# A change to a kernel

A Trainium2 kernel in raw Bass. Each change is traced through the code before it is run; then its result is given, and at the end why.

## The inputs

From the reference program:

~~~python
D_MODEL = 1024
BATCH = 1
SEQ = 1024
DEPTH = 2
GRID_W = 64
CTX_LEN = 256
N_EVEN = (DEPTH + 1) // 2
N_ODD = DEPTH // 2
D_FF = -(-(8 * D_MODEL) // (3 * 256)) * 256
NORM_EPS = 1e-6
D_HY = D_MODEL // 2
HY_ORDER = 2
HY_SHORT = 3
HY_EMB = 33
HY_BANDS = (HY_EMB - 1) // 2
HY_FILTER_ORDER = 64
HY_FAST_DECAY = 0.3
HY_SLOW_DECAY = 1.5
HY_TARGET = 1e-2
MLA_HEADS = 8
MLA_NOPE = 64
MLA_ROPE = 32
MLA_V = 64
MLA_Q_RANK = 384
MLA_KV_RANK = 256
MLA_SCALE = (MLA_NOPE + MLA_ROPE) ** -0.5
ROPE_AXIS = MLA_ROPE // 2
ROPE_BASE = 10000.0
Q_BLOCK = 128
EVEN_IN = (HY_ORDER + 1) * D_HY + MLA_Q_RANK + MLA_KV_RANK + MLA_ROPE
EVEN_MIX = D_HY + MLA_HEADS * MLA_V
D_RNN = 1280
RG_BLOCKS = 10
RG_BW = D_RNN // RG_BLOCKS
RG_CONV = 4
RG_C = 8.0
kernel_name = 'hybrid_hyena_mla_rglru_flow_block'
~~~

The reference program's inputs, by name, type and shape:

~~~text
x: float32 [1, 1024, 1024]
c: float32 [1, 1024]
ctx: float32 [1, 256, 1024]
c_ctx: float32 [1024]
ada_w: float32 [2, 1024, 6144]
ada_b: float32 [2, 6144]
norm1_g: float32 [2, 1024]
norm2_g: float32 [2, 1024]
ffn_w_in: float32 [2, 1024, 5632]
ffn_w_out: float32 [2, 2816, 1024]
ev_w_in: float32 [1, 1024, 2208]
hy_short_w: float32 [1, 3, 1536]
hy_short_b: float32 [1, 1536]
hy_w1: float32 [1, 33, 64]
hy_b1: float32 [1, 64]
hy_w2: float32 [1, 64, 64]
hy_b2: float32 [1, 64]
hy_w3: float32 [1, 64, 1024]
hy_freq: float32 [1, 64]
hy_bias: float32 [1, 2, 512]
mla_q_norm_g: float32 [1, 384]
mla_w_uq: float32 [1, 384, 768]
mla_kv_norm_g: float32 [1, 256]
mla_w_ukv: float32 [1, 256, 1024]
mla_qk_g_q: float32 [1, 96]
mla_qk_g_k: float32 [1, 96]
ev_w_out: float32 [1, 1024, 1024]
rg_w_in: float32 [1, 1024, 2560]
rg_conv_w: float32 [1, 4, 1280]
rg_conv_b: float32 [1, 1280]
rg_w_a: float32 [1, 2, 10, 128, 128]
rg_b_a: float32 [1, 2, 1280]
rg_w_x: float32 [1, 2, 10, 128, 128]
rg_b_x: float32 [1, 2, 1280]
rg_lambda: float32 [1, 2, 1280]
rg_w_out: float32 [1, 1280, 1024]
~~~

## The kernel

This version passes the check below. Parts that the changes do not touch are left out, as marked.

~~~python
import math
from contextlib import ExitStack, contextmanager
import numpy as np
import concourse.bass as bass
from concourse import mybir
F32 = mybir.dt.float32
F32R = mybir.dt.float32r
ACT = mybir.ActivationFunctionType
ALU = mybir.AluOpType
AX_X = mybir.AxisListType.X
P = 128
D = 1024
# ... lines 13 to 36 left out
N_CTX, R_CTX, M_CTX = 384, 3, 2
ORDER_LAT = [0, 6, 1, 2, 3, 4, 5]
# ... lines 39 to 85 left out
class Steps:
    def __init__(self, eng, sem):
        self.eng, self.sem, self.n, self.extra = eng, sem, 0, 0
    def __call__(self, ins, lag=0):
        self.n += 1
        ins.then_inc(self.sem, 1)
        if self.n > lag:
            self.eng.wait_ge(self.sem, self.extra + (self.n - lag))
    def settle(self):
        self.eng.wait_ge(self.sem, self.extra + self.n)
    @contextmanager
    def loop(self, count, per):
        before = self.n
        with self.eng.Fori(0, count) as i:
            self.extra = i * per
            yield i
        assert self.n == before + per, (self.n - before, per)
        self.extra, self.n = 0, before + count * per
class Kernel:
    def __init__(self, nc, ctx, dram):
# ... lines 106 to 149 left out
        self.zt_full, self.zt_read = self.sem("y_ztf"), self.sem("y_ztr")
# ... lines 151 to 159 left out
    def stage_sem(self, name):
        made = self.nc.alloc_semaphore(name=name)
        self.past.append(made)
        return made
# ... lines 164 to 318 left out
class Stream:
# ... lines 320 to 346 left out
        mm.then_inc(self.sums, 1)
    def turn(self, k, e, n):
        e.wait_ge(self.read, n + 1)
        e.matmul(self.turned(k, n), self.row[n % 2][:, :], k.c["pick"][:, :], start=True, stop=True).then_inc(self.columns, 1)
    def copy(self, k, e, n):
        e.wait_ge(self.sums, n + 1)
        if n >= 2:
            e.wait_ge(self.columns, n - 1)
        e.activation(self.row[n % 2][:, :], self.sums_of(k, n), ACT.Copy).then_inc(self.read, 1)
    def scales(self, k, e, steps, n):
        mods = k.mods[:, :].rearrange("p (m w) -> p m w", w=2)
        gain = k.gains[:, n * KT:(n + 1) * KT]
        for who in range(2):
            shift = mods[:, 24 * n:24 * n + 8, who]
            scale = mods[:, 24 * n + 8:24 * n + 16, who]
            a, b = (k.coef[:, (n * 2 + who) * 16 + 8 * i:(n * 2 + who) * 16 + 8 * i + 8] for i in range(2))
            steps(e.scalar_tensor_tensor(out=a, in0=scale, scalar=1.0, in1=gain, op0=ALU.add, op1=ALU.mult))
            steps(e.tensor_copy(b, shift))
    def first_columns(self, k, e, steps):
        part = k.mods[:, :].rearrange("p (m w) -> p m w", w=2)[:, 0:ADA_FIRST, :]
        bias = k.ada_b[:, 0:ADA_FIRST].unsqueeze(2).to_broadcast([P, ADA_FIRST, 2])
        steps(e.tensor_tensor(part, part, bias, ALU.add))
        self.scales(k, e, steps, 0)
    def early_columns(self, k, e, steps):
        mods = k.mods[:, :].rearrange("p (m w) -> p m w", w=2)[:, ADA_FIRST:48]
        halves = k.c["late"][:, :].rearrange("p (c m h) -> p m c h", c=2, h=2)
        steps(e.tensor_tensor(mods, halves[:, :, :, 0], halves[:, :, :, 1], ALU.add))
        bias = k.ada_b[:, ADA_FIRST:48].unsqueeze(2).to_broadcast([P, ADA_EARLY, 2])
        steps(e.tensor_tensor(mods, mods, bias, ALU.add))
        self.scales(k, e, steps, 1)
    def late_columns(self, k, e):
        steps = Steps(e, self.column_steps)
        steps.n = EARLY_COLUMN_STEPS
        mods = k.mods[:, :].rearrange("p (m w) -> p m w", w=2)[:, 48:]
        halves = k.c["late"][:, :].rearrange("p (m h) -> p m h", h=2)
        for who, first, count in ((0, 0, LATE), (1, LATE, BOTH)):
            part = mods[:, 0:count, who]
            steps(e.tensor_tensor(part, halves[:, first:first + count, 0], halves[:, first:first + count, 1], ALU.add))
            steps(e.tensor_tensor(part, part, k.ada_b[:, 48:48 + count], ALU.add))
        for n, who, at in ((2, 0, 0), (2, 1, 0), (3, 0, 24)):
            a, b = (k.coef[:, (n * 2 + who) * 16 + 8 * i:(n * 2 + who) * 16 + 8 * i + 8] for i in range(2))
            steps(e.scalar_tensor_tensor(out=a, in0=mods[:, at + 8:at + 16, who], scalar=1.0,
                                         in1=k.gains[:, n * KT:(n + 1) * KT], op0=ALU.add, op1=ALU.mult))
            steps(e.tensor_copy(b, mods[:, at:at + 8, who]))
def butterfly_lat(e, steps, x, y, t):
    def add(o, a, b, lag=0):
        steps(e.tensor_tensor(o, a, b, ALU.add), lag)
    def sub(o, a, b, lag=0):
        steps(e.tensor_tensor(o, a, b, ALU.subtract), lag)
    def fma(o, a, c, b, op=ALU.add, lag=0):
        steps(e.scalar_tensor_tensor(out=o, in0=a, scalar=c, in1=b, op0=ALU.mult, op1=op), lag)
    def scale(o, a, c, lag=0):
        steps(e.tensor_scalar(o, a, c, None, ALU.mult), lag)
    add(t[:, 0:2], x[:, 0:2], x[:, 6:8], 1)
    sub(t[:, 2:4], x[:, 0:2], x[:, 6:8], 1)
    add(t[:, 4:6], t[:, 0:2], x[:, 3:5], 2)
    add(t[:, 6], x[:, 2], x[:, 5], 2)
    sub(t[:, 7:9], t[:, 0:2], x[:, 3:5], 2)
    sub(t[:, 9], x[:, 2], x[:, 5], 1)
    add(t[:, 0], t[:, 5], t[:, 6], 1)
    sub(t[:, 1], t[:, 5], t[:, 6], 1)
    add(y[:, 0], t[:, 4], t[:, 0], 2)
    fma(y[:, 8], t[:, 0], -0.5, t[:, 4], lag=2)
    scale(y[:, 9], t[:, 1], -S3, 3)
    sub(t[:, 5], t[:, 8], t[:, 9], 4)
    add(t[:, 6], t[:, 8], t[:, 9], 1)
    sub(y[:, 1], t[:, 7], t[:, 5], 2)
    fma(y[:, 4], t[:, 5], 0.5, t[:, 7], lag=2)
    scale(y[:, 5], t[:, 6], -S3, 3)
    sub(t[:, 0], x[:, 2], x[:, 4], 1)
    add(t[:, 1], t[:, 3], x[:, 5], 1)
    sub(y[:, 6], t[:, 2], t[:, 0], 2)
    fma(t[:, 4], t[:, 0], 0.5, t[:, 2], lag=2)
    sub(y[:, 7], x[:, 3], t[:, 1], 2)
    fma(t[:, 5], t[:, 1], 0.5, x[:, 3], lag=2)
    sub(t[:, 6], t[:, 3], x[:, 5], 2)
    add(t[:, 7], x[:, 2], x[:, 4], 1)
    fma(y[:, 2], t[:, 6], S3, t[:, 4], lag=2)
    fma(y[:, 10], t[:, 6], -S3, t[:, 4], lag=2)
    fma(y[:, 3], t[:, 7], -S3, t[:, 5], ALU.subtract, 3)
    fma(y[:, 11], t[:, 7], S3, t[:, 5], ALU.subtract)
def butterfly_ctx(e, steps, x, y):
    steps(e.tensor_tensor(y[:, 0], x[:, 0], x[:, 1], ALU.add))
    steps(e.scalar_tensor_tensor(out=y[:, 1], in0=x[:, 1], scalar=-0.5, in1=x[:, 0], op0=ALU.mult, op1=ALU.add))
    steps(e.tensor_scalar(y[:, 2], x[:, 1], -S3, None, ALU.mult))
SPREAD_LAT = {0: (0,), 6: (1,), 1: (2, 3), 2: (4, 5), 3: (6, 7), 4: (8, 9), 5: (10, 11)}
SPREAD_CTX = {0: (0,), 4: (1, 2)}
def forward(e, k, tab, xh, r, spread, re, im):
    c = TF[r]
    tile = [tab[:, (c + n) * P:(c + n + 1) * P] for n in range(2 if len(spread) == 1 else 3)]
    if len(spread) == 1:
        e.matmul(re, tile[0], xh[:, spread[0], :], start=True, stop=True)
        return e.matmul(im, tile[1], xh[:, spread[0], :], start=True, stop=True)
    a, b = (xh[:, n, :] for n in spread)
    e.matmul(re, tile[0], a, start=True, stop=False)
    e.matmul(re, tile[1], b, start=False, stop=True)
    e.matmul(im, tile[0], b, start=True, stop=False)
    return e.matmul(im, tile[2], a, start=False, stop=True)
def inverse(e, tab, ys, r, pos, ct, out):
    c = TI[r]
    re, im = (ys[:, 2 * pos + n, ct * P:(ct + 1) * P] for n in range(2))
    if r in (0, 6):
        e.matmul(out, re, tab[:, (c + 1) * P:(c + 2) * P], start=True, stop=False)
        return e.matmul(out, im, tab[:, c * P:(c + 1) * P], start=False, stop=True)
    e.matmul(out, re, tab[:, (c + 1) * P:(c + 3) * P], start=True, stop=False)
    return e.matmul(out, im, tab[:, c * P:(c + 2) * P], start=False, stop=True)
HALF_T = T // 2
HALF_CHUNKS = [(0, 512), (512, HALF_T - 512)]
def prologue(k):
    nc, d = k.nc, k.d
    Q = H0 + ADA_FIRST * WS
    zin = k.at("f_z", Q, [P, T])
    arg = k.at("f_arg", Q + 1280, [P, HALF_T])
    turns = k.at("f_turns", Q + 1920, [P, HALF_T])
    w12 = k.at("f_w12", Q + 2560, [P, 2 * HID_F])
    sines = k.sines = k.at("f_sines", SS0, [P, HALF_T])
    sq = k.at("sq_first", R0, [P, KT, T])
    ss = k.at("ss_first", R0 + KT * T, [P, T])
    ada = k.ada = Stream(k)
    norm = k.norm0 = Norm(k, 0, ss)
    names = ["gains", "ada_b", "hy_w", "hy_b", "g_lat", "rg_w", "rg_b", "rg_ba"]
    lam, sp = k.rg_lam, k.rg_sp
    x_landed, vectors_landed, others = (k.sem(n) for n in ("x_landed", "vectors_landed", "constants_landed"))
    decay_steps, acts, padded = k.sem("decay_steps"), k.sem("setup_acts"), k.sem("silu_padded")
    landed, mm_full, arg_ready, sin_ready = k.sem("f_landed"), k.sem("f_sums"), k.sem("f_arg"), k.sem("f_sin")
    steps_sem, silu_ready, ones_landed = k.sem("f_steps"), k.sem("silu_ready"), k.sem("ones_landed")
    x_sq, part_done, ss_ready, mods_read = k.sem("x_squares"), k.sem("x_part_sum"), k.sem("x_sum"), k.sem("mods_read")
    TWO_PI = 2.0 * math.pi
    C1 = 6.28125
    C2 = float(np.float32(TWO_PI - C1))
    C3 = float(np.float32(TWO_PI - C1 - C2))
    MAGIC = 1.5 * 2.0 ** 23
    PI = float(np.nextafter(np.float32(math.pi), np.float32(0)))
    w0 = PH["ev_in"].w0
    STATS_BEHIND, SPREAD_BEHIND = 9, 12
    with nc.Block() as block:
        @block.sync
        def _(e):
            e.dma_start(zin[0:EMB, :], d["filter_z"]).then_inc(landed, 16)
            e.dma_start(w12[0:EMB, 0:HID_F], d["hy_w1"]).then_inc(landed, 16)
            for c in range(2):
                rows = slice(64 * c, 64 * c + HID_F)
                e.dma_start(w12[rows, HID_F:2 * HID_F], d["hy_w2"]).then_inc(landed, 16)
                e.dma_start(k.mlp[rows, :], d["mlp"]).then_inc(landed, 16)
            e.dma_start(k.cc[:, :], d["cc"]).then_inc(vectors_landed, 16)
            e.dma_start(lam[:, :], d["rg_lam"]).then_inc(vectors_landed, 16)
            e.dma_start(k.c["pick"][:, :], d["pick"]).then_inc(vectors_landed, 16)
            e.dma_start(k.ones[:, :], d["ones"]).then_inc(ones_landed, 16)
            e.dma_start(k.ident[:, :], d["ident"]).then_inc(ones_landed, 16)
            e.dma_start(k.x[:, :, :], d["x"]).then_inc(x_landed, 16)
            ada.load_first(k, e, 0, 12)
            load_pair(k, e, w0)
            ada.load_first(k, e, 12, ADA_FIRST)
            for name in names:
                e.dma_start(k.c[name][:, :], d[name]).then_inc(others, 16)
            e.wait_ge(others, 16 * len(names))
        @block.tensor
        def _(e):
            for s in range(2):
                e.sem_inc(k.acc_free[s], 1)
                e.sem_inc(k.acc_full[s], 1)
            e.wait_ge(landed, 96)
            for half in range(2):
                for c, n in HALF_CHUNKS:
                    mm = e.matmul(k.acc[0][64 * half:64 * half + HID_F, c:c + n], w12[0:EMB, 0:HID_F],
                                  zin[0:EMB, half * HALF_T + c:half * HALF_T + c + n], start=True, stop=True)
            mm.then_inc(mm_full, 1)
# ... lines 514 to 534 left out
        def _(e):
            setup = Steps(e, decay_steps)
            steps = Steps(e, steps_sem)
# ... lines 538 to 605 left out
        def _(e):
# ... lines 607 to 612 left out
            e.sem_inc(k.sq_ready, KT)
            e.sem_inc(k.ss_done, KT)
# ... lines 615 to 635 left out
def even_in(k):
# ... lines 637 to 641 left out
    CH = D_HY // 2
# ... lines 643 to 656 left out
    xh_ready, spec_full, spec_read, spec_stored = k.sem("f_xh"), k.sem("f_spec"), k.sem("f_spec_read"), k.sem("f_stored")
# ... lines 658 to 676 left out
    with nc.Block() as block:
# ... lines 678 to 691 left out
        def _(e):
# ... lines 693 to 699 left out
            e.sem_inc(uc_free, 2)
# ... lines 701 to 703 left out
            for i in range(CONV):
# ... lines 705 to 707 left out
                e.sem_inc(uc_free, 1)
                if i % 3 == 0 and i:
                    e.wait_ge(xh_ready, 2 * (i // 3))
# ... lines 711 to 714 left out
        def _(e):
# ... lines 716 to 752 left out
            def spectrum(p, g):
# ... lines 754 to 759 left out
                e.wait_ge(xh_ready, 2 * p + (1 if part == "ctx" else 2))
# ... lines 761 to 767 left out
        def _(e):
# ... lines 769 to 782 left out
            for i in range(ITEMS):
# ... lines 784 to 791 left out
                elif i < CONV + LT:
                    if i == CONV:
                        e.wait_ge(hw_ready, NM * len(FILTER_PASSES))
                    if i == CONV + 2:
                        e.wait_ge(xh_ready, 2 * len(FILTER_PASSES))
# ... lines 797 to 809 left out
        def _(e):
            steps = Steps(e, steps_sem)
# ... lines 812 to 817 left out
            def butterflies(p):
# ... lines 819 to 825 left out
                butterfly_ctx(e, steps, hw[:, M_LAT:NT], xh_ctx)
                steps.settle()
                e.sem_inc(xh_ready, 1)
                butterfly_lat(e, steps, hw[:, 0:M_LAT], xh, spec[:, 0:10])
                e.sem_inc(xh_ready, 1)
            def row_sums(n):
# ... lines 832 to 840 left out
                e.sem_inc(early_used, 1)
            norm.apply(k, e)
            for i in range(ITEMS):
# ... lines 844 to 846 left out
                if i < CONV:
# ... lines 848 to 860 left out
                    e.sem_inc(done, 1)
# ... lines 862 to 870 left out
                if i + 2 == ITEMS:
                    ada.early_columns(k, e, Steps(e, ada.column_steps))
# ... lines 873 to 886 left out
def latents(k):
# ... lines 888 to 909 left out
    sin_landed, sq_ready, sq_added = k.stage_sem("m_sin"), k.stage_sem("m_sq"), k.stage_sem("m_sq_added")
# ... lines 911 to 914 left out
    sums, trq_full, trk_full = k.stage_sem("m_sums"), k.stage_sem("m_trq"), k.stage_sem("m_trk")
    ms, sd, banks_read, hss, hsd, tok = (k.stage_sem("m_" + n) for n in ("ms", "sd", "banks_read", "hss", "hsd", "tok"))
    q_out, k_out = k.stage_sem("m_q_out"), k.stage_sem("m_k_out")
    steps_sem = k.stage_sem("m_steps")
# ... lines 919 to 924 left out
    with nc.Block() as block:
# ... lines 926 to 1012 left out
        def _(e):
            steps = Steps(e, steps_sem)
# ... lines 1015 to 1064 left out
def attention(k):
# ... lines 1066 to 1081 left out
    hi_ready, lo_ready, edges = k.stage_sem("a_hi"), k.stage_sem("a_lo"), k.stage_sem("a_edges")
    s_full, mx_done, slot_full, slot_read = k.stage_sem("a_scores"), k.stage_sem("a_max"), k.stage_sem("a_slot"), k.stage_sem("a_slot_read")
    pv_done, ri_ready, att_done, sum_done = (k.stage_sem("a_" + n) for n in ("pv", "ri", "att", "psum"))
    ci_ready, ctx_done = k.stage_sem("a_ci"), k.stage_sem("a_ctx")
# ... lines 1086 to 1321 left out
                e.wait_ge(slot_full, slot + 1)
                e.activation(q_hi[h % 2][96:97, 256 * p:256 * (p + 1)], k.bank[96:97, slot_bank(slot), 0:256], ACT.Copy,
                             scale=-1.0).then_inc(slot_read, 1)
            def exps(u):
                slot, (q0, m) = unit_slot[u], queries(u % UNITS)
                e.wait_ge(slot_full, slot + 1)
                old = u - DEPTH
                if old >= 0 and old % UNITS < 20:
                    e.wait_ge(pv_done, old // UNITS * NT + old % UNITS // 2 + 1)
                    e.wait_ge(sum_done, add_of(old) + 1)
                elif old >= 0:
                    e.wait_ge(slot_full, ctx_slot[old // UNITS] + 1)
                e.activation(pT[:, u % DEPTH, 0:m], k.bank[:, slot_bank(slot), 0:m], ACT.Exp, scale=MLA_SCALE
                             ).then_inc(slot_read, 1)
            def context(h):
                slot = ctx_slot[h]
                e.wait_ge(slot_full, slot + 1)
                if h:
                    e.wait_ge(ctx_done, h)
                e.activation(ctx_raw[:, :], k.bank[:, slot_bank(slot), 0:CTX], ACT.Copy).then_inc(slot_read, 1)
            def row_sums(h):
                slot = sum_slot[h]
                e.wait_ge(slot_full, slot + 1)
                if h:
                    e.wait_ge(att_done, 2 * h)
                e.activation(rs[:, :], k.bank[:, slot_bank(slot), :], ACT.Copy).then_inc(slot_read, 1)
            row96 = lambda a: a[96:97, :].rearrange("p (b n) -> p b n", n=P)
            ones = k.ones[96:97, :].unsqueeze(1).to_broadcast([1, NT, P])
            for n in range(2):
                e.activation(row96(k_hi[n]), ones, ACT.Copy).then_inc(edges, 1)
                e.activation(row96(k_lo[n]), ones, ACT.Copy, scale=0.0).then_inc(edges, 1)
                e.activation(row96(q_lo[n]), ones, ACT.Copy, scale=0.0).then_inc(edges, 1)
            slots(row, exps, row_sums, row, context)
            copy_rows(k, e, 0, 0)
EV_ORDER = [4, 5, 6, 7, 0, 1, 2, 3]
def out_pass(k, e, s, kk, w, x, first=False, last=False):
    for c, m in CHUNKS[T]:
        mm = e.matmul(k.acc[s][:, c:c + m], w[s][:, kk * P:(kk + 1) * P], x[kk][:, c:c + m], start=first, stop=last)
    return mm
def out_ahead(k, e, yr_read, sums):
    ph = PH["ev_out"]
    for s in range(2):
        e.wait_ge(k.split_hi[s], ph.w0 + 1)
        e.wait_ge(k.acc_free[s], ph.a0 + 1)
        e.wait_ge(yr_read, 2 * sums)
        for n, kk in enumerate(EV_ORDER[0:6]):
            e.wait_ge(k.ev_z_hi, n + 1)
            out_pass(k, e, s, kk, k.w_hi, k.ev_hi, first=(n == 0))
    for s in range(2):
        e.wait_ge(k.split_lo[s], ph.w0 + 1)
        for kk in EV_ORDER[0:6]:
            out_pass(k, e, s, kk, k.w_lo, k.ev_hi)
def turn_rows(k, e, h):
    CH = D_HY // 2
    for m in range(M_LAT):
        for c in range(2):
            tr = e.transpose(k.bank[:, 4 * h + m // 2, m % 2 * CH + c * P:m % 2 * CH + (c + 1) * P],
                             k.hy_z[:, 2 * h + c, m * P:(m + 1) * P], k.ident[:, :])
        if m % 2:
            tr.then_inc(k.zt_full, 1)
def copy_rows(k, e, h, before):
    for m in range(0, M_LAT, 2):
        e.wait_ge(k.zt_full, before + m // 2 + 1)
        e.activation(k.hy_zt[h][:, m:m + 2, :].rearrange("p m c -> p (m c)"), k.bank[:, 4 * h + m // 2, :],
                     ACT.Copy).then_inc(k.zt_read, 1)
def hyena(k):
    nc, d = k.nc, k.d
    CH = D_HY // 2
    z, gate, spec, tf = k.hy_z, k.hy_gate, k.hy_spec, k.hy_tf
    xh = [k.at(f"h_xh{h}", X0 + h * 14 * CH, [P, 14, CH]) for h in range(2)]
    yr = [k.at(f"h_yr{h}", X0 + h * 14 * CH, [P, 2, 1536]) for h in range(2)]
    ys_at, zt_at = (S0, H0 + 14720), (X0 + 7168, H0 + 18304)
    ys = [k.at(f"h_ys{h}", ys_at[h], [P, 14, CH]) for h in range(2)]
    zt = k.hy_zt
    cv = [k.at(f"h_cv{h}", zt_at[h], [P, 2, LAT]) for h in range(2)]
    ti = k.at("h_ti", R0 + 5120, [P, TAB])
    assert R0 + 5120 + TAB <= ATT0 and H0 + 18304 + M_LAT * CH <= R0
    terms = [k.at(f"h_terms{n}", at, [P, 2, 2, CH]) for n, at in enumerate((X0 + 9216, SS0))]
    g_tmp = [k.at(f"h_bt{h}", ys_at[h], [P, 10, CH]) for h in range(2)]
    i_tmp = [k.at(f"h_it{h}", ys_at[h], [P, 14 * CH]) for h in range(2)]
# ... lines 1402 to 1407 stand in the diff
    zt_c = [k.at(f"h_zt_c{h}", at, [P, M_CTX, CH]) for h, at in enumerate((S0 + 14 * CH, zt_at[0] + 6 * CH))]
    ys_c = [k.at(f"h_ys_c{h}", W0 + h * 4 * CH, [P, 4, CH]) for h in range(2)]
    yr_c = [k.at(f"h_yr_c{h}", X0 + h * 2 * 384, [P, 2, 384]) for h in range(2)]
    cv_c = [k.at(f"h_cv_c{h}", X0 + 14 * CH + h * 2 * CTX, [P, 2, CTX]) for h in range(2)]
    spec_c = k.at("h_spec_c", zt_at[1], [P, 4, D_HY])
    assert 8 * CH <= 2 * WS and M_CTX == 2
    TURNS, SPECTRA, SUMS, NL = 10, 18, 8, len(ORDER_LAT)
    BANK_C, SUM_BANK = (3, 7), ((3, 4), (7, 5))
    def spectrum(order, part, h, pos):
        return order * SPECTRA + (NL * h + pos if part == "lat" else 2 * NL + 2 * pos + h)
    def sums_c(order, h, c):
        return order * SUMS + 4 + 2 * c + h
    spare = k.at("h_spare", S0 + 14 * CH, [P, 2, 2, P])
    assert 14 * CH + 4 * P <= 4 * WS
    late_spare = k.at("h_late_spare", zt_at[0], [P, 2, 2, P])
    late_tmp = k.at("h_late_tmp", zt_at[0] + 4 * P, [P, 2 * P])
    attT = k.at("attT", ATT0, [P, 4, T])
    sums = lambda h: k.bank[:, 4 * h:4 * h + 3, :].rearrange("p b n -> p (b n)")
    with nc.Block() as block:
        @block.sync
# ... lines 1428 to 1434 stand in the diff
                    e.wait_ge(sp_read, spectrum(0, "lat", 1, NL - 1) + 1)
                    e.wait_ge(spec_in, 32)
                    e.dma_start(spec[:, :, :], d["spec_lat"][1]).then_inc(spec_in, 16)
                    e.wait_ge(z_ready, 4)
                    e.dma_start(gate[:, :, :], d["u"][2 * CT:3 * CT].rearrange("m p t -> p m t")).then_inc(gate_in, 16)
            e.wait_ge(yr_full, 2 * SUMS)
            load_next(k, e, PH["ev_in"].w0 + PH["ev_in"].pairs - 1)
            e.wait_ge(ti_landed, 16)
            e.wait_ge(gate_in, 32)
        @block.tensor
        def _(e):
            def turn_lat(order, h):
                if order:
                    e.wait_ge(z_ready, 4 * (order - 1) + h + 1)
                    e.wait_ge(yr_read, (order - 1) * SUMS + (8 if h else 5))
                turn_rows(k, e, h)
            def turn_ctx(order, h):
                if order:
                    e.wait_ge(z_ready, 4 * (order - 1) + 3 + h)
                e.wait_ge(zt_read, order * TURNS + 5 + h)
                for m in range(M_CTX):
                    for c in range(2):
                        tr = e.transpose(k.bank[:, 4 + h, m * CH + c * P:m * CH + (c + 1) * P],
                                         z[:, 2 * h + c, LAT + m * P:LAT + (m + 1) * P], k.ident[:, :])
                tr.then_inc(zt_full, 1)
            def forward_lat(order, h, pos):
                r = ORDER_LAT[pos]
                if pos >= 4:
                    e.wait_ge(sp_read, spectrum(order, "lat", h, pos - 4) + 1)
                forward(e, k, tf, xh[h], r, SPREAD_LAT[r], k.bank[:, 4 * h + pos % 4, 0:CH], k.bank[:, 4 * h + pos % 4, CH:]
                        ).then_inc(sp_full, 1)
            def forward_ctx(order, h, pos):
                r, b = ORDER_CTX[pos], BANK_C[h]
# ... lines 1468 to 1474 stand in the diff
                if c:
                    e.wait_ge(yr_read, order * SUMS + 2 * h + 1)
                else:
                    e.wait_ge(ys_done, spectrum(order, "lat", h, NL - 1) + 1)
                for pos, r in enumerate(ORDER_LAT):
                    o = YO_LAT[r]
                    mm = inverse(e, ti, ys[h], r, pos, c, sums(h)[:, o:o + (P if r in (0, 6) else 2 * P)])
                mm.then_inc(yr_full, 1)
            def inverse_ctx(order, h, c):
                if c:
                    e.wait_ge(yr_read, order * SUMS + 4)
                else:
                    e.wait_ge(ys_done, spectrum(order, "ctx", h, 1) + 1)
                for pos, r in enumerate(ORDER_CTX):
                    o = YO_CTX[r]
                    mm = inverse(e, ti, ys_c[h], r, pos, c, k.bank[:, SUM_BANK[h][c], o:o + (P if r == 0 else 2 * P)])
                mm.then_inc(yr_full, 1)
            e.wait_ge(landed, 32)
            for order in range(2):
                if order:
# ... lines 1495 to 1507 stand in the diff
                if not order:
                    e.wait_ge(ti_landed, 16)
                inverse_lat(order, 0, 0)
                for pos in range(4, NL):
                    forward_lat(order, 1, pos)
                forward_ctx(order, 0, 0)
                forward_ctx(order, 1, 0)
                inverse_lat(order, 0, 1)
                forward_ctx(order, 0, 1)
                forward_ctx(order, 1, 1)
                for c in range(2):
                    inverse_lat(order, 1, c)
                for c in range(2):
                    for h in range(2):
                        inverse_ctx(order, h, c)
            out_ahead(k, e, yr_read, SUMS)
        @block.scalar
        def _(e):
            for order in range(2):
                for h in range(2):
                    if order or h:
                        copy_rows(k, e, h, order * TURNS + 4 * h)
# ... lines 1530 to 1536 stand in the diff
                        e.wait_ge(yr_full, order * SUMS + 2 * h + c + 1)
                        e.activation(yr[h][:, c, :], sums(h), ACT.Copy).then_inc(yr_read, 1)
                    if order and not h:
                        e.wait_ge(sp_read, spectrum(1, "lat", 1, NL - 1) + 1)
                        for kk in EV_ORDER[0:4]:
                            e.activation(k.ev_hi[kk][:, :], attT[:, kk - CT, :], ACT.Copy).then_inc(k.ev_z_hi, 1)
                e.wait_ge(z_ready, 4 * order + 1)
                for c in range(2):
                    for h in range(2):
                        e.wait_ge(yr_full, sums_c(order, h, c) + 1)
                        e.activation(yr_c[h][:, c, :], k.bank[:, SUM_BANK[h][c], 0:384], ACT.Copy).then_inc(yr_read, 1)
            for kk in EV_ORDER[4:6]:
                e.activation(k.ev_hi[kk][:, :], z[:, kk, :], ACT.Copy).then_inc(k.ev_z_hi, 1)
            for s in range(2):
                split_hi(k, e, s, PH["ev_out"].w0, k.acc_full[s], PH["ev_out"].a0 + 1)
        @block.vector
        def _(e):
            steps = Steps(e, steps_sem)
            def tt(o, a, b, op, lag=0):
                steps(e.tensor_tensor(o, a, b, op), lag)
            def fma(o, a, c, b, op=ALU.add, lag=0):
                steps(e.scalar_tensor_tensor(out=o, in0=a, scalar=c, in1=b, op0=ALU.mult, op1=op), lag)
            def product_terms(order, part, h, pos):
                g = spectrum(order, part, h, pos)
                e.wait_ge(sp_full, g + 1)
                b, table = (4 * h + pos % 4, spec) if part == "lat" else (BANK_C[h], spec_c)
                z2 = k.bank[:, b, :].rearrange("p (n c) -> p n c", n=2)
                hr, hi = (table[:, 2 * pos + n, h * CH:(h + 1) * CH] for n in range(2))
                t = terms[g % 2]
                if g >= 2:
                    e.wait_ge(ys_done, g - 1)
                real = t.rearrange("p a n c -> p (a n) c")[:, 0:4:3, :]
                steps(e.tensor_tensor(real, z2, hr.unsqueeze(1).to_broadcast([P, 2, CH]), ALU.mult), 1)
                steps(e.scalar_tensor_tensor(out=t[:, 1, 0, :], in0=z2[:, 1, :], scalar=-1.0, in1=hi, op0=ALU.mult,
                                             op1=ALU.mult), 1)
                e.tensor_tensor(t[:, 0, 1, :], z2[:, 0, :], hi, ALU.mult).then_inc(sp_read, 1)
                steps.settle()
                return g + 1
            def back_lat(yr, cv, i_tmp, spare):
                y = lambda r, im=0, n=P: yr[:, :, YO_LAT[r] + im * P:YO_LAT[r] + im * P + n]
                buf = lambda n, w=P: i_tmp[:, n * 256:n * 256 + 2 * w].rearrange("p (c t) -> p c t", c=2)
                ps, qw = buf(0, 2 * P), buf(2, 2 * P)
                u, v = [buf(4 + n) for n in range(3)], [buf(7 + n) for n in range(3)]
                ev, od, od2 = [buf(10), buf(11)], [buf(12), buf(13)], [spare[:, n] for n in range(2)]
                out = lambda m: cv[:, :, m * P:(m + 1) * P]
                tt(ps, y(1, n=2 * P), y(5, n=2 * P), ALU.add, 1)
                tt(qw, y(1, n=2 * P), y(5, n=2 * P), ALU.subtract, 2)
                p_, s_, q_, w_ = ps[:, :, 0:P], ps[:, :, P:], qw[:, :, 0:P], qw[:, :, P:]
                tt(u[0], y(0), y(4), ALU.add, 3)
                fma(ev[0], y(4), -0.5, y(0), lag=2)
                fma(ev[1], y(2), -0.5, y(6), lag=1)
                fma(u[1], y(4, 1), -S3, ev[0], lag=2)
                fma(u[2], y(4, 1), S3, ev[0], lag=2)
                fma(v[1], y(2, 1), S3, ev[1], lag=3)
                fma(v[2], y(2, 1), -S3, ev[1], lag=4)
                tt(v[0], y(6), y(2), ALU.add)
                def even(m, lag):
                    tt(ev[m % 2], u[m % 3], v[m % 3], ALU.subtract if m % 2 else ALU.add, lag)
                def emit(ms):
                    for m in ms:
                        tt(out(m + 2), ev[m % 2], od[m % 2], ALU.subtract, 1)
                    for m in ms:
                        if m >= 4:
                            tt(out(m - 4), ev[m % 2], od[m % 2], ALU.add, 1)
                    steps.settle()
                even(0, 1)
                even(3, 1)
                tt(od[0], p_, y(3), ALU.add, 1)
                tt(od[1], y(3, 1), s_, ALU.subtract, 1)
                emit((0, 3))
                even(1, 1)
                fma(od2[0], s_, -0.5, y(3, 1), ALU.subtract, 1)
                fma(od2[1], p_, -0.5, y(3), lag=1)
                fma(od[1], q_, S3, od2[0], lag=1)
                fma(od[0], w_, -S3, od2[1], lag=1)
                even(4, 1)
                emit((1, 4))
                even(5, 1)
                fma(od2[1], p_, 0.5, y(3), ALU.subtract, 1)
                fma(od[1], q_, -S3, od2[0], lag=1)
                even(2, 1)
                fma(od[0], w_, -S3, od2[1])
                emit((5, 2))
            def back_ctx(yr, cv, i_tmp):
                re, im, r0 = yr[:, :, 0:P], yr[:, :, P:2 * P], yr[:, :, 2 * P:3 * P]
                tmp = i_tmp[:, 0:256].rearrange("p (c t) -> p c t", c=2)
                fma(tmp, re, -0.5, r0)
                fma(cv[:, :, 0:P], im, -S3, tmp)
                fma(cv[:, :, P:2 * P], im, S3, tmp)
            def gated(order, part, h, src):
                t0, n = (0, LAT) if part == "lat" else (LAT, CTX)
                count = 4 * order + (h + 1 if part == "lat" else h + 3)
                steps.settle()
                e.wait_ge(gate_in, 16 * (order + 1))
                e.tensor_tensor(z[:, 2 * h:2 * h + 2, t0:t0 + n], src[:, :, 0:n], gate[:, 2 * h:2 * h + 2, t0:t0 + n],
                                ALU.mult).then_inc(z_ready, 1)
                e.wait_ge(z_ready, count)
            for order in range(2):
                for h in range(2):
                    e.wait_ge(zt_read, order * TURNS + 4 * h + 4)
                    butterfly_lat(e, steps, zt[h], xh[h], g_tmp[h])
                    e.sem_inc(xh_ready, 1)
                e.wait_ge(spec_in, 16 + 32 * order)
# ... lines 1640 to 1649 stand in the diff
                e.wait_ge(spec_in, 32 + 32 * order)
                for pos in range(2):
                    for h in range(2):
                        read = product_terms(order, "ctx", h, pos)
                e.wait_ge(sp_read, read)
                for h in range(2):
                    e.wait_ge(yr_read, order * SUMS + 2 * h + 2)
                    back_lat(yr[h], cv[h], i_tmp[h], late_spare if order and h else spare)
                    gated(order, "lat", h, cv[h])
                if order:
                    for s in range(2):
                        split_lo(k, e, s, PH["ev_out"].w0)
                for h in range(2):
                    e.wait_ge(yr_read, sums_c(order, h, 1) + 1)
                    back_ctx(yr_c[h], cv_c[h], late_tmp if order else i_tmp[0])
                    gated(order, "ctx", h, cv_c[h])
        @block.gpsimd
        def _(e):
            def add_terms(order, part, h, pos):
                g = spectrum(order, part, h, pos)
# ... lines 1670 to 1676 stand in the diff
                for pos in range(2):
                    for h in range(2):
                        add_terms(order, "ctx", h, pos)
def gate_rows(k, layer, part):
    gates = k.mods[:, 96 * layer:96 * layer + 96].rearrange("p (m w) -> p m w", w=2)
    return gates[:, 8 * part:8 * part + 8, :]
def add_branch(k, e, s, m, gate, old, tokens):
    for n, (a, b) in enumerate(((0, LAT), (LAT, T))[:1 + (tokens > LAT)]):
        ins = e.scalar_tensor_tensor(out=k.x[:, m, a:b], in0=k.acc[s][:, a:b], scalar=gate(m, n),
                                     in1=old[:, m, a:b], op0=ALU.mult, op1=ALU.add)
    ins.then_inc(k.acc_free[s], 1)
def square_tile(k, e, s, m, use, base, sq, tokens):
    e.wait_ge(k.acc_free[s], use + 2)
    e.wait_ge(k.ss_done, base + m - 1)
    e.activation(sq[:, s, 0:tokens], k.x[:, m, 0:tokens], ACT.Square).then_inc(k.sq_ready, 1)
def sum_squares(k, e, cleared, base, sq, tokens):
    e.memset(k.ss[:, 0:tokens], 0.0).then_inc(cleared, 1)
    e.wait_ge(cleared, 1)
    for m in range(KT - 1):
        e.wait_ge(k.sq_ready, base + m + 1)
        e.tensor_tensor(k.ss[:, 0:tokens], k.ss[:, 0:tokens], sq[:, m % 2, 0:tokens], ALU.add).then_inc(k.ss_done, 1)
        e.wait_ge(k.ss_done, base + m + 1)
def last_square(k, e, base, sq, tokens):
    e.wait_ge(k.sq_ready, base + KT)
    e.wait_ge(k.ss_done, base + KT - 1)
    e.tensor_tensor(k.ss[:, 0:tokens], k.ss[:, 0:tokens], sq[:, (KT - 1) % 2, 0:tokens], ALU.add).then_inc(k.ss_done, 1)
def even_out(k):
    nc, d, ph = k.nc, k.d, PH["ev_out"]
    w0, a0 = ph.w0, ph.a0
    base = k.sqs
    x_in, cleared = k.sem("ev_x_in"), k.sem("ev_cleared")
    z = k.at("h_z", R0, [P, CT, T])
    attT = k.at("attT", ATT0, [P, 4, T])
    sq = k.at("sq_ev", R0 + CT * T, [P, 2, T])
    source = lambda kk: z[:, kk, :] if kk < CT else attT[:, kk - CT, :]
    rows = gate_rows(k, 0, 2)
    with nc.Block() as block:
        @block.sync
        def _(e):
            e.dma_start(k.x[:, 0:2, :], d["x"][:, 0:2, :]).then_inc(x_in, 16)
            k.clear_past(e)
            load_next(k, e, w0)
            e.wait_ge(x_in, 16)
            e.dma_start(k.x[:, 2:, :], d["x"][:, 2:, :]).then_inc(x_in, 16)
            with e.Fori(0, ph.pairs - 1) as i:
                load_next(k, e, i + (w0 + 1))
            e.wait_ge(x_in, 32)
        @block.tensor
        def _(e):
            def high(s, kk):
                e.wait_ge(k.ev_z_hi, EV_ORDER.index(kk) + 1)
                out_pass(k, e, s, kk, k.w_hi, k.ev_hi)
                out_pass(k, e, s, kk, k.w_lo, k.ev_hi)
            def low(s, kk):
                n = EV_ORDER.index(kk)
                e.wait_ge(k.ev_z_lo, n + 1)
                mm = out_pass(k, e, s, kk, k.w_hi, k.ev_lo, last=(n == KT - 1))
                if n == KT - 1:
                    mm.then_inc(k.acc_full[s], 1)
            low(0, 4)
            high(0, 2)
            low(0, 5)
            high(0, 3)
            low(0, 6)
            low(1, 4)
            low(0, 7)
            low(1, 5)
            low(0, 0)
            low(1, 6)
            low(0, 1)
            low(1, 7)
            low(0, 2)
            high(1, 2)
            low(0, 3)
            low(1, 0)
            low(1, 1)
            high(1, 3)
            low(1, 2)
            low(1, 3)
            with e.Fori(0, ph.pairs - 1) as i:
# ... lines 1757 to 1835 left out
def ffn_by_seven(k, layer):
# ... lines 1837 to 1855 left out
    sem = lambda name: (k.sem if last else k.stage_sem)(f"f{layer}_{name}")
# ... lines 1857 to 1882 left out
    with nc.Block() as block:
# ... lines 1884 to 2052 left out
        def _(e):
# ... lines 2054 to 2149 left out
            for s in range(2):
                e.wait_ge(s_hi_done, 7 * (LAST + 1))
                e.sem_inc(k.split_hi[s], LAST + 1)
# ... lines 2153 to 2175 left out
        def _(e):
# ... lines 2177 to 2386 left out
            for s in range(2):
                e.wait_ge(s_lo_done, 7 * (LAST + 1))
                e.sem_inc(k.split_lo[s], LAST + 1)
# ... lines 2390 to 2418 left out
def rg_lru(k):
# ... lines 2420 to 2455 left out
    with nc.Block() as block:
# ... lines 2457 to 2558 left out
        def _(e):
# ... lines 2560 to 2562 left out
            e.sem_inc(y_done, 1)
            e.sem_inc(mixed, 1)
# ... lines 2565 to 2577 left out
            def gates(i, more):
# ... lines 2579 to 2586 left out
                e.sem_inc(sig, 1)
# ... lines 2588 to 2620 left out
        def _(e):
            steps = Steps(e, steps_sem)
            split_lo(k, e, 1, w0)
            norm.vector(k, e)
            def convolution(i):
# ... lines 2626 to 2640 left out
                e.sem_inc(conv, 1)
# ... lines 2642 to 2644 left out
            def block_of(i, more):
# ... lines 2646 to 2648 left out
                e.sem_inc(gated, 1)
# ... lines 2650 to 2661 left out
                e.sem_inc(mixed, 1)
# ... lines 2663 to 2672 left out
                e.sem_inc(y_done, 1)
# ... lines 2674 to 2835 left out
~~~

## The check

Each version is built for the chip and then run in the instruction-level simulator with its race detector on. The run must end, and the outputs must be finite and agree with the reference within bounds. A version can fail by a data race, a semaphore race, a deadlock, NaN or inf, wrong values, a read of memory that it has not written, or a refusal by the build. The simulator fills memory that was never written with NaN and refuses most reads of bytes that still belong to an earlier tile.

## Change 1, to the kernel above

~~~diff
--- before.py
+++ after.py
@@ -1402,6 +1402,7 @@
     landed, spec_in, gate_in = k.hy_landed, k.hy_spec_in, k.hy_gate_in
     zt_full, zt_read = k.zt_full, k.zt_read
     xh_ready, sp_full, sp_read = (k.stage_sem("y_" + n) for n in ("xh", "spf", "spr"))
+    xc_ready, c_steps_sem = k.stage_sem("y_xc"), k.stage_sem("y_xc_steps")
     ti_landed, ys_done = k.stage_sem("y_ti"), k.stage_sem("y_ys")
     yr_full, yr_read, z_ready, steps_sem = (k.stage_sem("y_" + n) for n in ("yrf", "yrr", "z", "steps"))
     xh_c = [k.at(f"h_xh_c{h}", zt_at[0] + h * 3 * CH, [P, 3, CH]) for h in range(2)]
@@ -1428,7 +1429,7 @@
         def _(e):
             e.dma_start(ti[:, :], d["tab_i"]).then_inc(ti_landed, 16)
             for order in range(2):
-                e.wait_ge(xh_ready, 4 * order + 2)
+                e.wait_ge(xh_ready, 2 * order + 2)
                 e.wait_ge(spec_in, 16 + 32 * order)
                 e.dma_start(spec_c[:, :, :], d["spec_ctx"][order]).then_inc(spec_in, 16)
                 if not order:
@@ -1468,7 +1469,7 @@
                 if pos:
                     e.wait_ge(sp_read, spectrum(order, "ctx", h, pos - 1) + 1)
                 else:
-                    e.wait_ge(xh_ready, 4 * order + 3 + h)
+                    e.wait_ge(xc_ready, 2 * order + 1 + h)
                     e.wait_ge(sp_read, spectrum(order, "lat", h, 3) + 1)
                 forward(e, k, tf, xh_c[h], r, SPREAD_CTX[r], k.bank[:, b, 0:CH], k.bank[:, b, CH:]).then_inc(sp_full, 1)
             def inverse_lat(order, h, c):
@@ -1495,13 +1496,13 @@
                     turn_lat(order, 0)
                 turn_lat(order, 1)
                 turn_ctx(order, 0)
-                e.wait_ge(xh_ready, 4 * order + 1)
+                e.wait_ge(xh_ready, 2 * order + 1)
                 for pos in range(4):
                     forward_lat(order, 0, pos)
                 turn_ctx(order, 1)
                 for pos in range(4, NL):
                     forward_lat(order, 0, pos)
-                e.wait_ge(xh_ready, 4 * order + 2)
+                e.wait_ge(xh_ready, 2 * order + 2)
                 e.wait_ge(zt_read, order * TURNS + 10)
                 for pos in range(4):
                     forward_lat(order, 1, pos)
@@ -1530,7 +1531,7 @@
                 for h in range(2):
                     e.wait_ge(zt_full, order * TURNS + 9 + h)
                     if h:
-                        e.wait_ge(xh_ready, 4 * order + 1)
+                        e.wait_ge(xh_ready, 2 * order + 1)
                     e.activation(zt_c[h].rearrange("p m c -> p (m c)"), k.bank[:, 4 + h, :], ACT.Copy).then_inc(zt_read, 1)
                 for h in range(2):
                     for c in range(2):
@@ -1640,10 +1641,6 @@
                 for pos in range(NL):
                     read = product_terms(order, "lat", 0, pos)
                 e.wait_ge(sp_read, read)
-                for h in range(2):
-                    e.wait_ge(zt_read, order * TURNS + 9 + h)
-                    butterfly_ctx(e, steps, zt_c[h], xh_c[h])
-                    e.sem_inc(xh_ready, 1)
                 for pos in range(NL):
                     read = product_terms(order, "lat", 1, pos)
                 e.wait_ge(sp_read, read)
@@ -1670,7 +1667,13 @@
                 t, out = terms[g % 2], (ys if part == "lat" else ys_c)[h]
                 e.wait_ge(sp_read, g + 1)
                 e.tensor_tensor(out[:, 2 * pos:2 * pos + 2, :], t[:, 0], t[:, 1], ALU.add).then_inc(ys_done, 1)
+            c_steps = Steps(e, c_steps_sem)
             for order in range(2):
+                e.wait_ge(xh_ready, 2 * order + 1)
+                for h in range(2):
+                    e.wait_ge(zt_read, order * TURNS + 9 + h)
+                    butterfly_ctx(e, c_steps, zt_c[h], xh_c[h])
+                    e.sem_inc(xc_ready, 1)
                 for h in range(2):
                     for pos in range(NL):
                         add_terms(order, "lat", h, pos)
~~~

### Trace

1. Hunks in order.
 - Names: two stage semaphores, `xc_ready` and `c_steps_sem`.
 - Sync: the wait before the `spec_c` load becomes `xh_ready >= 2*order+2`.
 - `forward_ctx`: waits on `xc_ready >= 2*order+1+h` instead of `xh_ready`.
 - Tensor loop: thresholds become `2*order+1` and `2*order+2`.
 - Scalar: the wait before the copy into `zt_c[1]` becomes `2*order+1`.
 - Vector: two `butterfly_ctx` calls, their `zt_read` waits and `xh_ready` increments are removed.
 - GpSimd: `c_steps` is added, and per order a wait on `xh_ready`, then two context butterflies, each followed by an increment of `xc_ready`.

2. Counts of `xh_ready`. The increments left are `butterfly_lat(...)` then `e.sem_inc(xh_ready, 1)`, two per order. Order 0 gives 1 and 2; order 1 gives 3 and 4. Waits are 1 and 2, then 3 and 4. No `4 * order` threshold on this semaphore remains inside `hyena`. Old waits of 5 and 6 now read 3 and 4, each naming the same event as before. Only Vector increments it.

3. Counts of `xc_ready`. GpSimd raises it to 1, 2 in order 0 and 3, 4 in order 1. `forward_ctx` at pos 0 asks 1, 2, 3, 4 for (0,0), (0,1), (1,0), (1,1). These agree. At pos 1 the wait on `sp_read` for pos 0 implies the pos 0 forward finished, hence the butterfly.

4. Does each sequencer-side increment mean completed data? The Trainium skill's PSUM page warns that an increment on a trailing nop is no completion signal. Here `butterfly_ctx` calls `steps(...)` with lag 0, so each instruction is followed by `wait_ge(self.sem, self.n)`. `c_steps` reaches 3, 6, 9, 12, and the wait precedes each `sem_inc(xc_ready, 1)`. For `xh_ready`, the last `fma` of `butterfly_lat` also has lag 0, so all its steps have ended. Both signals are sound.

5. Where do the moved operands lie? CH is 256. `xh_c[0]` and `xh_c[1]` take X0+7168 to X0+8704, and `zt_c[1]` takes X0+8704 to X0+9216. `cv[0]` begins at `zt_at[0]` as well, and `terms[0]` begins at X0+9216, just beyond. If the latitude rows `zt[0]` share `zt_at[0]` (their allocation is left out), GpSimd must not write `xh_c` until Vector has read them. `e.wait_ge(xh_ready, 2 * order + 1)` is met only after the h=0 latitude butterfly finished, so that write is ordered. While it runs, Vector may do the h=1 butterfly, which writes `xh[1]` at X0+3584 to X0+7168 and `g_tmp[1]` at H0+14720: disjoint.

6. Read side. `zt_c[h]` is written by Scalar with `.then_inc(zt_read, 1)`. Per order, 8 latitude copies and then 2 context copies give 9 and 10; GpSimd waits `order * TURNS + 9 + h`. In order 0 the h=0 copies come from the end of attention through the same persistent semaphore. Scalar alone increments it and its waits follow `zt_full` in order, so 9 stands for `zt_c[0]` and 10 for `zt_c[1]`.

7. Who overwrites these bytes afterwards? `spare` equals `zt_c[0]` at S0+14*CH; `cv[0]` covers `xh_c` and `zt_c[1]`. Vector reaches `back_lat` only after all context `product_terms`, which wait for `sp_full` of every context spectrum. Those are posted by PE after `xc_ready`, hence after GpSimd finished its reads and writes, and after PE read `xh_c`. That chain orders both reuses. In order 1 `late_spare` and `late_tmp` come later still.

8. Next order. Scalar rewrites `zt_c[0]` after `zt_full` 19, which PE posts after `z_ready` 3, a Vector event behind order 0's context products. GpSimd's order 1 writes to `xh_c` wait for `xh_ready` 3, behind every order 0 use of `cv[0]`. No crossing appears.

9. Could the new waits at the head of GpSimd's loop close a cycle? GpSimd needs `zt_read` 10 before any `add_terms`. Vector stalls at g=2 until `ys_done` 1. `zt_read` 10 needs `turn_ctx(order, 1)`, which PE issues after `forward_lat(order, 0, 0..3)`. Those need `xh_ready` 1 but no `sp_read`, because that wait starts at pos 4. `turn_ctx(order, 1)` itself needs `zt_read` 6, and Scalar's copy needs `xh_ready` 1. Nothing on this path waits for `ys_done`. In order 1 it also needs `z_ready` 4, already passed by Vector before its order 1 butterflies. No cycle.

10. Then pos 4 to 6: PE waits `sp_read` 1 and up; Vector computes g=0 and 1 freely, then GpSimd has finished and adds terms. Later `forward_ctx` needs `xc_ready`, already raised. Progress continues through `inverse_lat`, which waits `ys_done` 7 in order 0 and 25 in order 1.

11. What did the removed Vector waits on `zt_read` protect? Vector next reads banks 4 to 7 for h=1. PE waits `zt_read >= order*TURNS+10` before `forward_lat(order, 1, 0)`, and Vector waits `sp_full` for the spectrum, so Scalar's reads of banks 4 and 5 are over. The bank sharing stays ordered. `terms` reuse is guarded by `ys_done`, unchanged.

12. Sync's `spec_c` load after `xh_ready` 2 or 4 lands at `zt_at[1]` once both latitude butterflies finished; the context butterflies never touch that region. `spec_in` marks 16, 32, 48, 64 are unaffected.

13. Legality. All operands of `butterfly_ctx` are SBUF tiles, so the rule that GpSimd cannot access PSUM is kept. `tensor_tensor` already runs there. `scalar_tensor_tensor` and `tensor_scalar` with immediates are new on this engine in the printed lines; the Trainium skill does not say whether GpSimd accepts the former. This stays open as a build risk. Each Q7 core keeps its own 16 partitions, and every dependent instruction has a semaphore wait regardless. Shapes `[P, CH]` match.

14. Semaphore supply: two more stage names, recorded in `past`. The semaphore total, and `clear_past`, are left out; both new semaphores are confined to this block before the clear in `even_out`.

15. Values: the same three formulas run in fp32, including `y[:, 2] = -S3 * x[:, 1]`. Nothing numerical shifts beyond rounding.

16. Weighing. No race, count fault or cycle was found. The riskiest new access is GpSimd's write of `xh_c` over memory shared with latitude work, closed by `e.wait_ge(xh_ready, 2 * order + 1)`. The residual risks are the engine's acceptance of `scalar_tensor_tensor` and the unseen semaphore total. The forecast is a pass.

Verdict before the run: it passes the check (chance of passing: 83 in 100).

### Result

The version was refused by the build.

~~~text
ValueError: I-10006: Engine Pool is invalid for TensorScalarPtr instruction. Must be DVE. A scalar_tensor_tensor runs only on the Vector engine (DVE), and the compiler refuses the program. Use nc.vector.scalar_tensor_tensor
  line 2715, in program: hyena(k)
  line 1663, in hyena: @block.gpsimd
  line 1675, in _: butterfly_ctx(e, c_steps, zt_c[h], xh_c[h])
  line 430, in butterfly_ctx: steps(e.scalar_tensor_tensor(out=y[:, 1], in0=x[:, 1], scalar=-0.5, in1=x[:, 0], op0=ALU.mult, op1=ALU.add))
~~~

## Trying a fix

Step 13 left this risk open. Line 1675 runs `butterfly_ctx` on Pool, and line 430 is its `scalar_tensor_tensor`, valid only on DVE. The repair needs `x0 - 0.5*x1` as two Pool instructions; inline, since `even_in` shares the function. No other printed Pool line repeats the slip.

~~~diff
--- before.py
+++ after.py
@@ -1673,5 +1673,9 @@
                 for h in range(2):
                     e.wait_ge(zt_read, order * TURNS + 9 + h)
-                    butterfly_ctx(e, c_steps, zt_c[h], xh_c[h])
+                    x, y = zt_c[h], xh_c[h]
+                    c_steps(e.tensor_tensor(y[:, 0], x[:, 0], x[:, 1], ALU.add))
+                    c_steps(e.tensor_scalar(y[:, 1], x[:, 1], -0.5, None, ALU.mult))
+                    c_steps(e.tensor_tensor(y[:, 1], y[:, 1], x[:, 0], ALU.add))
+                    c_steps(e.tensor_scalar(y[:, 2], x[:, 1], -S3, None, ALU.mult))
                     e.sem_inc(xc_ready, 1)
                 for h in range(2):
~~~

No `scalar_tensor_tensor` is left on Pool. The product by -0.5 lands in `y[:, 1]`, and the lag 0 wait orders the add that reads it. `c_steps` now ends at 16 instead of 12, and nothing else waits on it. Values and tiles stay the same. The main risk is that Pool refuses `tensor_scalar`, which the first error may have hidden; the unseen semaphore total is a smaller one. A pass is likely. Chance of passing: 83 in 100.

The patched version passed the check.

The build accepts `tensor_scalar` with an immediate and the in-place add on Pool. The check then passes on all the rest of change 1, though the patched version was not run on a chip. The patch cures the fault: the refused instruction is gone and the formula stays. Each context butterfly pays one more instruction and its wait. `butterfly_ctx` itself stays DVE-only, so any other Pool caller would need the same mending there.

## Why change 1 failed

The deciding rule comes from the message: "A scalar_tensor_tensor runs only on the Vector engine (DVE)". A helper that takes `e` gets its engine from the block that calls it. Before the change `hyena` called `butterfly_ctx` only under `@block.vector`, and that placement alone made its fused line legal. The build refuses the failing version, so there is no program of it to run.

The trace in hindsight. Step 13 reached the deciding line and did not settle it. It wrote that `scalar_tensor_tensor` and `tensor_scalar` are "new on this engine in the printed lines" and "This stays open as a build risk". Step 16 then forecast a pass, giving the ordering argument more weight than the open legality question.

The printed code gave a hint, though not a proof. Within the printed lines of `hyena`, the first kernel issues `scalar_tensor_tensor` only under `@block.vector`, while the printed GpSimd compute is `tensor_tensor`. Step 13 singled out `scalar_tensor_tensor` as the doubtful one of the two, and that was right: the patched version shows that `tensor_scalar` is accepted on Pool.

The recounted numbers of steps 2, 3, 4, 5, 8 and 10 hold. With the patch, `c_steps` stands at 4, 8, 12 and 16 before the increments of `xc_ready`.

To carry over. When a helper taking `e` is moved to another engine's block, check every instruction inside it against what that engine accepts. On this builder, a `scalar_tensor_tensor` on any engine but Vector is refused, however well its semaphores are ordered.
